# A change to a kernel

A Trainium2 kernel in Tile. Each change is traced through the code before it is run; then its result is given, and at the end why.

## The inputs

From the reference program:

~~~python
D_MODEL = 1024
BATCH = 1
SEQ = 512
DEPTH = 2
N_META = 16
N_MIXERS = 2
EXPAND = 2
D_INNER = EXPAND * D_MODEL
RMS_EPS = 1e-6
N_RWKV_LAYERS = (DEPTH + 1) // 2
N_MLA_LAYERS = DEPTH // 2
RWKV_HEAD = 64
RWKV_HEADS = D_INNER // RWKV_HEAD
DECAY_LORA = 64
AAA_LORA = 64
RWKV_WIDTHS = (D_INNER, D_INNER, D_INNER, D_INNER, DECAY_LORA, AAA_LORA)
N_LERP = len(RWKV_WIDTHS)
RWKV_IN = sum(RWKV_WIDTHS)
GN_EPS = 64e-5
MLA_HEADS = 16
QK_NOPE = 128
QK_ROPE = 64
V_HEAD = 128
Q_LORA = 512
KV_LORA = 256
MLA_IN = Q_LORA + KV_LORA + QK_ROPE + D_INNER
ROPE_THETA = 10000.0
Q_BLOCK = 128
kernel_name = "hybrid_rwkv7_mla_meta_sandwich"
_drawn_inputs = setup_inputs
def setup_inputs(seed: int = 0) -> dict:
    key = jax.random.key(seed)
    ks = jax.random.split(key, 24)
    f32 = jnp.float32
    nrm = lambda k, shape, s: jax.random.normal(k, shape, f32) * s
    NR, NM = N_RWKV_LAYERS, N_MLA_LAYERS
    return {
        "x": nrm(ks[0], (BATCH, SEQ, D_MODEL), 1.0),
        "meta_tokens": nrm(ks[1], (N_META, D_MODEL), 1.0),
        "norm_pre": 1.0 + nrm(ks[2], (DEPTH, D_MODEL), 0.02),
        "norm_post": 1.0 + nrm(ks[3], (DEPTH, D_MODEL), 0.02),
        "rwkv_mu": jax.random.uniform(ks[4], (NR, N_LERP, D_MODEL), f32),
        "rwkv_w_in": nrm(ks[5], (NR, D_MODEL, RWKV_IN), D_MODEL ** -0.5),
        "rwkv_w0": -2.0 + nrm(ks[6], (NR, D_INNER), 0.5),
        "rwkv_w2": nrm(ks[7], (NR, DECAY_LORA, D_INNER), 0.5 * DECAY_LORA ** -0.5),
        "rwkv_a0": nrm(ks[8], (NR, D_INNER), 0.1),
        "rwkv_a2": nrm(ks[9], (NR, AAA_LORA, D_INNER), 0.5 * AAA_LORA ** -0.5),
        "rwkv_k_k": 0.85 + nrm(ks[10], (NR, D_INNER), 0.05),
        "rwkv_k_a": 1.0 + nrm(ks[11], (NR, D_INNER), 0.05),
        "rwkv_r_k": nrm(ks[12], (NR, D_INNER), 0.1),
        "rwkv_ln_w": 1.0 + nrm(ks[13], (NR, D_INNER), 0.02),
        "rwkv_ln_b": nrm(ks[14], (NR, D_INNER), 0.02),
        "rwkv_w_out": nrm(ks[15], (NR, D_INNER, D_MODEL), D_INNER ** -0.5),
        "mla_w_in": nrm(ks[16], (NM, D_MODEL, MLA_IN), D_MODEL ** -0.5),
        "mla_q_norm": 1.0 + nrm(ks[17], (NM, Q_LORA), 0.02),
        "mla_w_q_up": nrm(ks[18], (NM, Q_LORA, MLA_HEADS * (QK_NOPE + QK_ROPE)), Q_LORA ** -0.5),
        "mla_kv_norm": 1.0 + nrm(ks[19], (NM, KV_LORA), 0.02),
        "mla_w_kv_up": nrm(ks[20], (NM, KV_LORA, MLA_HEADS * (QK_NOPE + V_HEAD)), KV_LORA ** -0.5),
        "mla_w_out": nrm(ks[21], (NM, D_INNER, D_MODEL), D_INNER ** -0.5),
    }
def setup_inputs(seed=0):
    import zlib
    import numpy as np
    out = dict(_drawn_inputs(seed))
    spreads = {}
    factors = {'rwkv_k_k': 3.247,
     'rwkv_ln_w': 2.969,
     'mla_q_norm': 5.321,
     'mla_kv_norm': 3.479,
     'rwkv_ln_b': 3.634}
    for name, (base, spread) in spreads.items():
        noise = np.random.default_rng([zlib.crc32(name.encode()), seed]).standard_normal(out[name].shape)
        drawn = base * np.exp(spread * noise) if base else spread * noise
        out[name] = __import__('jax').numpy.asarray(drawn.astype(out[name].dtype))
    for name, factor in factors.items():
        out[name] = (out[name] * factor).astype(out[name].dtype)
    return out
~~~

## The kernel

This version passes the check below. Parts that the changes do not touch are left out, as marked.

~~~python
from contextlib import ExitStack
import concourse.bass as bass
import concourse.tile as tile
from concourse import mybir
F32 = mybir.dt.float32
F32R = mybir.dt.float32r
F16 = mybir.dt.float16
AF = mybir.ActivationFunctionType
ALU = mybir.AluOpType
PSUM = bass.MemoryType.PSUM
D = 1024
DI = 2048
T = 528
NM = 16
KT = 8
NP = 16
HT = 264
# ... lines 18 to 20 left out
class Par:
# ... lines 22 to 24 left out
    def add(cls, name, w):
# ... lines 26 to 32 left out
):
    Par.add(_n, _w)
class Places:
    prior = {}
    def __init__(self, pool, bufs):
        self.pool, self.bufs, self.rings = pool, bufs, {}
    def tile(self, shape, dt, name, tag=None):
        t = self.pool.tile(list(shape), dt, name=name, tag=tag or name)
        ring = self.rings.setdefault(tag or name, [])
        if len(ring) >= self.bufs:
            Places.prior[t.tensor.name] = ring[-self.bufs]
        ring.append(t.tensor.name)
        return t
class K:
# ... lines 47 to 52 left out
    def pool(self, name, bufs, space=None, ctx=None):
        kw = {} if space is None else {"space": space}
        return Places((ctx or self.ctx).enter_context(self.tc.tile_pool(name=name, bufs=bufs, **kw)), bufs)
    def consts(self):
# ... lines 57 to 59 left out
        self.ones, self.ident, self.center = (cp.tile([128, 128], F32, name=n) for n in ("ones", "ident", "center"))
# ... lines 61 to 64 left out
        for i, (name, x) in enumerate((("eps_gn", GN_EPS), ("one", 1.0), ("eps_rms", RMS_EPS))):
# ... lines 66 to 68 left out
    def load(self, nc):
        nc.sync.dma_start(self.par, self.a["par"])
        yield
        nc.sync.dma_start(self.ident, self.a["cst"][:, 0:128])
# ... lines 73 to 76 left out
        nc.vector.tensor_scalar(self.omka, self.par[:, o : o + w], -1.0, 1.0, ALU.mult, ALU.add)
        nc.vector.tensor_copy(self.bones, self.center)
        nc.vector.scalar_tensor_tensor(self.center, self.center, -1.0 / 64, self.ident, ALU.mult, ALU.add)
# ... lines 80 to 83 left out
    def split(self, hi, lo, x):
        nc = self.nc
        nc.scalar.activation(hi, x, AF.Copy)
        nc.vector.tensor_tensor(lo, x, hi, ALU.subtract)
HALVES = ((0, HT), (HT, T))
class Later:
    def __init__(self, flow, name):
        self.flow, self.name = flow, name
    def __getattr__(self, method):
        def note(*args, **kw):
            self.flow.note(self.name, method, args, kw)
# ... lines 95 to 101 stand in the diff
        self.tensor, self.vector, self.scalar = Later(self, "tensor"), Later(self, "vector"), Later(self, "scalar")
        self.gpsimd, self.sync = Later(self, "gpsimd"), Later(self, "sync")
        self.step = []
        self.free = {"tensor": 0.6, "vector": 0.6, "scalar": 0.6, "gpsimd": 0.6, "sync": 0.18}
        self.ready = {}
        self.ring, self.before, self.closed, self.read = {}, {}, {}, {}
# ... lines 108 to 110 left out
        self.events = set()
        self.waiting, self.done = [], False
        self.cut = {}
    def psum(self, pool, shape, name, tag, bufs):
        t = pool.tile(list(shape), F32, name=name, tag=tag)
        r = self.ring.setdefault(tag, [])
        if len(r) >= bufs:
            self.before[t.tensor.name] = r[len(r) - bufs]
        r.append(t.tensor.name)
        return t
    def note(self, eng, method, args, kw):
        aps = [x for x in list(args) + list(kw.values()) if isinstance(x, bass.AP)]
        if not aps:
            self.step.append(Op(eng, (method, args, kw), 1.3, set(), set(), set(), set()))
# ... lines 125 to 132 left out
        if eng == "tensor" and self.step and self.step[-1].eng == "tensor":
            op = self.step[-1]
            op.calls.append(call)
# ... lines 136 to 139 left out
        else:
            self.step.append(Op(eng, call, cost, outs, set(names), {x.tensor.name for x in ins if x.space == PSUM}, banks))
    def later(self, stage):
        self.waiting.append(stage)
    def takers(self):
        while True:
# ... lines 146 to 148 left out
            yield from self.waiting.pop(0)
    def keys(self, x):
        name = x.tensor.name
        cut = self.cut.get(name)
        if cut is None:
# ... lines 154 to 156 left out
        return [(name, i) for i in range(2) if (o < cut, e >= cut)[i]]
    def event(self, key):
        self.step[-1].events.append(key) if self.step else self.events.add(key)
    def last(self, t):
        self.step[-1].closes.append(t.tensor.name)
    def until(self, *keys):
        return lambda: all(k in self.events for k in keys)
# ... lines 164 to 226 left out
    def issue(self, step, i, t):
        op = step.pop(i)
# ... lines 229 to 258 left out
        if op.events:
            if step:
                step[-1].events += op.events
            else:
                self.events.update(op.events)
    def hungry(self, t):
        i = int(t / self.TICK)
        need = 1.05 * self.BUSY - self.columns.get(i, 0)
        rate = 2.2e3 if self.columns.get(i - 1, 0) >= self.BUSY else 1.15e3
        spare = (i + 1) * self.TICK - t - need / rate
        return need > 0 and -0.2 < spare < self.SPARE
    def run(self, stages):
        stages = [[g, None, None] for g in stages]
        while True:
            best, known = None, len(self.events)
            for i, s in enumerate(stages):
# ... lines 275 to 292 left out
                    if s[1] is None:
                        continue
                for j in range(len(s[1])):
# ... lines 296 to 303 stand in the diff
                continue
            if best is None:
                assert all(s[0] is None and s[1] is None for s in stages), [
# ... lines 307 to 312 left out
class Op:
    def __init__(self, eng, call, cost, outs, ins, reads, banks):
        self.eng, self.calls, self.cost, self.outs, self.ins, self.reads, self.banks = eng, [call], cost, outs, ins, reads, banks
        self.events, self.closes = [], []
        self.wide = eng == "tensor" and cost[0][2] >= 256
def bc(m, n):
    return m.unsqueeze(1).to_broadcast([m.shape[0], n, m.shape[1]])
def chunks(t):
    return t[:, NM:T].rearrange("p (c t) -> p c t", t=64), t[:, 0:NM]
H0, H1 = slice(0, 64), slice(64, 128)
class Layer0:
    def __init__(self, g, cx, flow, feed):
# ... lines 325 to 332 left out
        self.st = {}
        nc = g.nc
        self.masks = m = self.l[1].tile([128, 10, 64], F16, name="masks", tag="masks")
        self.mI, self.mS = m[:, 0, :], m[:, 1, :]
        self.mL = [m[:, 2 + i, :] for i in range(6)]
        self.mQ, self.id16 = m[:, 8, :], m[:, 9, :]
    def tl(self, bufs, shape, tag, dt=F32):
        return self.l[bufs].tile(list(shape), dt, name=self.g.nm(tag), tag=tag)
    def psum(self, tag, cols, bufs):
        return self.flow.psum(self.g.banks[tag], (128, cols), self.g.nm(tag), tag, bufs)
    def one(self):
        return self.psum("pw", 512, 4)
# ... lines 345 to 347 left out
    def headsum(self, x, high, low, eng):
# ... lines 349 to 351 left out
        eng.tensor_tensor(lo, x, hi, ALU.subtract)
        yield
        out = [(q, v, slice(b, e)) for (q, v), (b, e) in zip(self.two(), HALVES)]
# ... lines 355 to 365 left out
            yield
            nc.vector.tensor_copy(self.masks[:, 5 * i : 5 * i + 5], raw.rearrange("p (m t) -> p m t", t=64))
            yield
# ... lines 369 to 377 stand in the diff
            xs.append(wide[2 * k + 1][:, 0:T])
            nc.sync.dma_start(xs[k], a["xt"][k])
            nc.vector.memset(self.u[k][:, 0:1], 0.0)
# ... lines 381 to 383 left out
        self.dx = xs
        self.place()
        part = [tl(1, (128, T), "P"), tl(1, (128, T), "gx")]
        nc.scalar.preload_act_table_set(EXP_LN)
        for k in range(KT):
            if k < 2:
                nc.scalar.activation(part[k], xs[k], AF.Square)
            else:
                sq = tl(1, (128, T), ("c", "a")[k % 2])
                nc.scalar.activation(sq, xs[k], AF.Square)
                yield
                (nc.gpsimd if k in (3, 5) else nc.vector).tensor_tensor(part[k % 2], part[k % 2], sq, ALU.add)
# ... lines 396 to 408 left out
        for k in range(KT):
# ... lines 410 to 412 left out
            nc.gpsimd.tensor_tensor(self.dx[k], u[:, :T], u[:, 1:], ALU.subtract)
            nc.event(("u", k))
            yield
        self.places += [self.spare, tl(1, (128, T), "ysq", F32R)]
        nc.event("u")
        yield
# ... lines 419 to 429 stand in the diff
        late = {1: ("lora", 4), 0: ("lora", 5)}
        pools = {4: g.xkp, 5: g.xrp, 1: g.xkp, 0: g.xrp}
        yield self.flow.until("norm")
        for c in (2, 4, 5, 3, 1, 0):
            if c in late:
                yield self.flow.until(late[c])
            for k in range(lane, KT, 2):
                yield self.flow.until("u" if k == KT - 1 else ("u", k))
                xc = tl(1, (128, T), ("sq", "inv")[lane])
                nc.vector.scalar_tensor_tensor(xc, self.dx[k], g.p(f"mu{c}", k), self.u[k][:, 1:], ALU.mult, ALU.add)
                yield
                if c == 3:
                    h, l = tl(2, (128, T), "k", F32R), tl(2, (128, T), "r", F32R)
                    nc.scalar.activation(h, xc, AF.Copy)
                    nc.vector.tensor_tensor(l, xc, h, ALU.subtract)
# ... lines 445 to 448 left out
                if c == 2:
                    h, l = self.places[2 * k], self.places[2 * k + 1]
# ... lines 451 to 453 left out
                nc.vector.tensor_tensor(l, xc, h, ALU.subtract)
# ... lines 455 to 457 left out
        nc.event(("lerps", lane))
        yield
    def order(self):
        o = [("v", j) for j in range(NP)]
        i, j, n = ORDER
        s = o[:i] + [("lora", 4)] + o[i:j] + [("lora", 5)] + o[j:n]
# ... lines 464 to 467 left out
    def units(self):
        base = {"v": 32, "k": 16, "r": 0, "g": 48, "lora": 60}
        o = self.order()
        for x, i in [(x, i) for i in range(2) for x in o[:3]] + [(x, i) for x in o[3:] for i in range(2)]:
            self.feed.add((x, i), self.g.a["wr"][base[x[0]] + x[1]][:, 512 * i : 512 * i + 512], 3)
        self.feed.third([u[0] for u in self.feed.units[0][:AHEAD]], lambda: self.tl(1, (128, 512), "X1"))
    def gemm(self):
        o, flow = self.order(), self.flow
        yield self.flow.until(("x", 2, 0))
        yield from self.multiply(o[:3], ("pg", "pw", "pw"))
        for n, x in enumerate(o[3:]):
            kind, j = x
            early = kind == "lora" or n % 2 and (kind == "v" or kind == "g" and ("within", NP - 1, 1) in flow.events and (j < 10 or ("finish", NP - 1) in flow.events))
# ... lines 481 to 485 left out
    def multiply(self, group, where):
        g, nc, flow = self.g, self.nc, self.flow
        outs = []
        for w in where:
            outs.append(self.two(w))
# ... lines 491 to 520 left out
    def out_k(self, p, out):
        if p >= 2:
            yield self.flow.until(("prepare", p - 2))
        o = self.st.setdefault(p, {})["k"] = self.tl(2, (128, T), "k")
        self.evacuate(o, out)
        yield
    def out_r(self, p, out):
        o = self.st[p]["r"] = self.tl(2, (128, T), "r")
# ... lines 529 to 531 left out
    def out_lora(self, c, out):
        nc, tl = self.nc, self.tl
        full = tl(1, (128, T), "P")
# ... lines 535 to 538 left out
        st = self.lora[c]
        nc.vector.tensor_copy(st[H0], hi[H0])
        nc.vector.tensor_tensor(st[H1], full[H1], hi[H1], ALU.subtract)
        nc.event(("lora", c))
        yield
    def decays(self, lane):
        g, nc, tl, flow = self.g, self.nc, self.tl, self.flow
        if lane == 0:
            m = self.rmask = tl(1, (128, 9 * 64), "X0", F16)[:, 0:T]
# ... lines 548 to 554 stand in the diff
            return t
        raw = read(lane)
        yield flow.until(("lora", 4), ("lora", 5), ("lerps", 0), ("lerps", 1))
        for j in range(lane, NP, 2):
            whi, wlo = (tl(1, (128, 256), t, F32R) for t in names[1:3])
            nc.scalar.activation(whi, raw, AF.Copy)
            nc.vector.tensor_tensor(wlo, raw, whi, ALU.subtract)
# ... lines 562 to 565 left out
            for i, (c, name) in enumerate(((4, "w0"), (5, "a0"))):
                out = self.two()
                ws = slice(i * 128, (i + 1) * 128)
# ... lines 569 to 575 stand in the diff
                    o = tl(2, (128, T), "o")
                    nc.vector.tensor_tensor_scan(o, self.rmask, s, 0.0, ALU.mult, ALU.add)
                    s = o
                nc.sync.dma_start((g.d_c, g.d_a)[i][j], s)
                yield
        if lane:
# ... lines 582 to 598 left out
    def out_g(self, p, out):
        g, nc, tl = self.g, self.nc, self.tl
        if p < 8:
            x, s = (g.xrp.tile([128, T], F32, name=g.nm("gx"), tag=f"x{z}{p}") for z in "hl")
        else:
            x = tl(1, (128, T), ("sq", "inv")[p % 2])
        self.evacuate(x, out)
# ... lines 606 to 612 stand in the diff
        yield
        nc.scalar.activation(s, s, AF.Exp, scale=-1.0)
        (nc.gpsimd if p < 8 else nc.vector).tensor_tensor(s, s, x, ALU.mult)
        self.later.append((p, s))
        nc.event(("silu", p))
        yield
    def gate(self):
        g, nc, tl = self.g, self.nc, self.tl
        ys = []
        yield self.flow.until(("prepare", NP - 1))
        for p in range(NP):
            for i in range(len(ys) + p, min(p + 2, NP)):
                yield self.flow.until(("finish", i))
                ys.append(tl(2, (128, T), "k"))
# ... lines 627 to 629 left out
            _, s = self.later.pop(0)
            y = ys.pop(0)
# ... lines 632 to 641 left out
            nc.vector.tensor_tensor(l, y, h, ALU.subtract)
            if p < 8 or p >= NP - 2:
                nc.event(("Y", p))
# ... lines 645 to 650 left out
    def place_y(self, p):
        g = self.g
        pool, k = (g.xrp, p) if p < 8 else (g.xkp, p - 8)
        g.Y[p] = [pool.tile([128, T], F32R, name=g.nm("y"), tag=f"x{z}{k}") for z in "hl"]
        return g.Y[p]
    def reload(self):
        g, nc = self.g, self.nc
        for p in range(8, NP - 2):
# ... lines 659 to 661 left out
            nc.event(("Y", p))
            yield
    def prepare(self):
        g, nc, tl = self.g, self.nc, self.tl
        yield self.flow.until(("lerps", 0), ("lerps", 1), "decays2")
        for p in range(NP):
            c = tl(1, (128, T), "c")
            at = tl(1, (128, T), "a")
# ... lines 670 to 679 stand in the diff
            k, r = s["k"], s["r"]
            sq = tl(1, (128, T), "sq")
            nc.scalar.activation(sq, k, AF.Square, scale=g.p("k_k", p))
            yield
            sums = yield from self.headsum(sq, "inv", "P", nc.gpsimd)
            inv = tl(1, (128, T), "inv")
            for q, v, ts in sums:
                nc.vector.tensor_scalar(inv[:, ts], v, 1e-24, None, ALU.max)
                nc.last(q)
            yield
            nc.scalar.activation(inv, inv, AF.Ln)
            nc.scalar.activation(inv, inv, AF.Exp, scale=-0.5)
            yield
            P = tl(1, (128, 9, 65), "P")
            nc.gpsimd.memset(P[:, :, 0:1], 1.0)
            cm, c0 = chunks(c)
            nc.scalar.activation(P[:, 1:9, 1:65], cm, AF.Exp, scale=-KAPPA)
            nc.scalar.activation(P[:, 0, 1 : NM + 1], c0, AF.Exp, scale=-KAPPA)
# ... lines 698 to 700 left out
            PC = s["PC"] = tl(4, (128, 9), "PC")
            nc.gpsimd.tensor_copy(PC[:, 0:1], P[:, 0, NM : NM + 1])
            nc.gpsimd.tensor_copy(PC[:, 1:9].unsqueeze(2), P[:, 1:9, 64:65])
            yield
            tmp = tl(1, (128, T), "sq")
            nc.gpsimd.tensor_scalar(tmp, at, g.p("k_a", p), g.omka[:, p : p + 1], ALU.mult, ALU.add)
# ... lines 707 to 711 left out
            kk = inv
            nc.vector.scalar_tensor_tensor(kk, k, g.p("k_k", p), inv, ALU.mult, ALU.mult)
            if p >= 1:
                yield self.flow.until(("sides", p - 1), ("products", p - 1))
            if p == 2:
                yield self.flow.until(("v", NP - 1))
# ... lines 718 to 730 stand in the diff
                    nc.vector.tensor_tensor(KB[hs, 1:9, z, :], xm[hs], ym[hs], ALU.mult)
                    nc.gpsimd.tensor_tensor(KB[hs, 0, z, 0:NM], x0[hs], y0[hs], ALU.mult)
                    yield
            xm, x0 = chunks(kk)
            for hs, z, eng in ((H0, 0, nc.vector), (H1, 1, nc.gpsimd)):
                eng.tensor_tensor(ALR[hs, 1:9, z, :], xm[hs], P[hs, 1:9, 0:64], ALU.mult)
# ... lines 737 to 746 stand in the diff
            yield
            for q, v, ts in (yield from self.headsum(r, "P", "inv", nc.gpsimd)):
                nc.vector.tensor_tensor(r[:, ts], v, vx[:, ts], ALU.mult)
                nc.last(q)
            nc.sync.dma_start(g.d_b[p], r)
            nc.event(("prepare", p))
            yield
    def within(self):
        for p in range(NP):
# ... lines 756 to 763 stand in the diff
    def sides(self):
        for p in range(NP):
            yield self.flow.until(("prepared", p))
            if p == 1:
                yield self.flow.until(("v", NP - 1))
            if p >= 2:
                yield self.flow.until(("recur", p - 2))
            yield from self.side(p)
    def blocks(self):
# ... lines 773 to 780 left out
        self.Lb = self.tl(1, (128, 9, 128), "Lb", F16)
        nc.gpsimd.memset(self.Lb, 0.0)
# ... lines 783 to 785 left out
        for lv in range(4):
            nc.gpsimd.memset(self.X[lv], 0.0)
            for hs in (H0, H1):
# ... lines 789 to 794 stand in the diff
            yield from self.blocks()
            for n in ("Tm", "Mh", "Q"):
                setattr(self, n, self.tl(1, (128, 9, 64), n, F16))
            for t in (self.Tm, self.Mh, self.Q):
                flow.cut[t.tensor.name] = CUT * 64
            for t in (self.Mb, self.Qb, self.Lb, *self.X):
                flow.cut[t.tensor.name] = CUT * 128
            flow.cut[self.Xs.tensor.name] = CUT * 32
            flow.events.add("blocks")
        yield flow.until("blocks")
        for p in range(NP):
            yield flow.until(("products", p))
            yield from self.inverse(p, lane)
    def products(self, p):
        g, nc, tl = self.g, self.nc, self.tl
# ... lines 810 to 822 stand in the diff
            qs = [self.one() for _ in range(2)]
# ... lines 824 to 830 stand in the diff
                    nc.vector.tensor_tensor(dst, src, bc(m, 4), ALU.mult)
                    if n == 2:
                        nc.last(qs[i])
                    yield
        gm = []
# ... lines 836 to 842 stand in the diff
                nc.vector.tensor_tensor(dst, src.rearrange("p c t -> p (c t)"), m[:, 0:NM], ALU.mult)
            nc.last(q)
# ... lines 845 to 851 stand in the diff
        s = self.st[p]
        KB, vx = s["KB"], s["vx"]
        SV = s["SV"] = tl(2, (128, 9, 2, 64), "SV")
        KBt = s["KBt"] = tl(2, (128, 9, 128), "KBt")
        nc.gpsimd.memset(SV[H0, 0, 0, :], 0.0)
        nc.gpsimd.memset(SV[H1, 0, 1, :], 0.0)
        def swap(out, t0):
            for hs, other in ((H0, H1), (H1, H0)):
# ... lines 860 to 869 stand in the diff
        qv = q.rearrange("p (c t) -> p c t", t=64)
        for c in range(8):
            swap(qv[:, c, :], NM + 64 * c)
            if c % 4 == 3:
                yield
        nc.scalar.activation(SV[H0, 1:9, 1, :], qv[H0], AF.Copy)
# ... lines 876 to 883 stand in the diff
                nc.tensor.transpose(qv[:, i, :], KB[:, c + i + 1].rearrange("p s t -> p (s t)"), g.ident)
            yield
            nc.scalar.activation(KBt[:, c + 1 : c + 5, :], qv, AF.Copy)
            nc.last(q)
            yield
        nc.event(("sides", p))
        yield
    def inverse(self, p, lane):
# ... lines 892 to 904 stand in the diff
            nc.vector.tensor_tensor(Qb[hs, :, hs], Mb[hs, :, hs], bc(self.mQ[hs], nn), ALU.mult)
        yield
        def product(rhs, *lhs, n=64):
            q = self.one()
            qv = q[:, 0 : nn * n].rearrange("p (c t) -> p c t", t=n)
            for ci in range(nn):
                for i, l in enumerate(lhs):
                    nc.tensor.matmul(qv[:, ci, :], l[:, ci, :], rhs(ci), start=(i == 0), stop=(i == len(lhs) - 1))
            return q, qv
        def half(v, b, i):
            return v.rearrange("p (c o b) -> p c o b", o=2, b=b)[:, :, i, :]
        flat = lambda t: t.rearrange("p c t -> p (c t)")
        I = self.id16
        q, v = product(lambda ci: I, Mb)
        nc.vector.tensor_tensor(Tm, v, bc(self.mL[0], nn), ALU.mult)
        nc.last(q)
        yield
        for lv in range(1, 6):
            b = 1 << lv
            x = self.Xs[:, c0:c1]
            x4 = x.rearrange("p c (g b) -> p c g b", b=b)
            m = half(self.mL[lv], b, 0)
            q, v = product(lambda ci: half(Tm[:, ci, :], b, 0), Mb, n=32)
            nc.vector.tensor_tensor(x4, v.rearrange("p c (g b) -> p c g b", b=b),
                                    m.unsqueeze(1).to_broadcast([128, nn, 32 // b, b]), ALU.mult)
            nc.last(q)
            if lv < 5:
                X = self.X[lv - 1][:, c0:c1]
                for hs in (H0, H1):
                    nc.scalar.activation(X[hs, :, hs].rearrange("p c (g o b) -> p c g o b", o=2, b=b)[:, :, :, 0, :], x4[hs], AF.Copy)
            yield
            q, v = product(lambda ci: x[:, ci, :], Qb, n=32)
            nc.scalar.activation(half(flat(Tm), b, 0), v.rearrange("p c (g b) -> p (c g) b", b=b), AF.Copy)
# ... lines 938 to 941 left out
            q, v = product(lambda ci: half(Qb[:, ci, :], b, 1), X)
            nc.scalar.activation(half(flat(Qb), b, 1), v.rearrange("p c (g b) -> p (c g) b", b=b), AF.Copy)
# ... lines 944 to 947 left out
        q, v = product(lambda ci: Tm[:, ci, :], Mb, Lb)
        yield
        for hs in (H0, H1):
            nc.scalar.activation(Tb[hs, :, hs], Tm[hs], AF.Copy)
        for hs in (H0, H1):
            nc.vector.tensor_tensor(Eb[hs, :, hs], bc(self.id16[hs], nn), v[hs], ALU.subtract)
        nc.last(q)
        yield
        q, v = product(lambda ci: I, Tb)
# ... lines 957 to 965 stand in the diff
    def chunk(self, p, ci, small, xs, y, taken):
        nc, tl = self.nc, self.tl
        s = self.st[p]
        ALR, SV, KBt, MR = (s[x] for x in ("ALR", "SV", "KBt", "MR"))
        PC = s["PC"][:, ci : ci + 1]
        n = NM if ci == 0 else 64
        heads = ((H0, 0), (H1, 1))
# ... lines 973 to 978 stand in the diff
        nc.vector.tensor_copy(xs[H0], own(x, 0))
        nc.scalar.activation(xs[H1], own(x, 1), AF.Copy)
        if ci < 8:
# ... lines 982 to 999 stand in the diff
        yield
        if ci < 8:
            x = small()[:, 0:128]
# ... lines 1003 to 1012 stand in the diff
        taken(v)
        nc.event(("chunk", p, ci))
        yield
    def recur(self):
        nc, tl = self.nc, self.tl
        for p in range(NP):
            yield self.flow.until(("chunk", p, 0))
            Y = self.st[p]["Y"]
            small = lambda: self.psum("pc", 512, 1)
            for cs in ((1, 2, 3, 4), (5, 6, 7)):
                yp = self.psum("py", 512, 1)
                for i, ci in enumerate(cs):
                    if ci == CUT:
                        yield self.flow.until(("within", p, 1))
                    def taken(y):
                        if ci == cs[-1]:
                            n = 64 * len(cs)
                            t0 = NM + 64 * (cs[0] - 1)
                            yv = yp[:, 0 : 2 * n].rearrange("p (c s t) -> p c s t", s=2, t=64)
                            for h, hs in enumerate((H0, H1)):
                                nc.scalar.activation(Y[hs, t0 : t0 + n].rearrange("p (c t) -> p c t", t=64), yv[hs, :, h, :], AF.Copy)
                            nc.last(yp)
                    yield from self.chunk(p, ci, small, tl(2, (128, 64), "xs"), lambda: yp[:, 128 * i : 128 * i + 128], taken)
    def ends(self, ci):
        nc, tl, flow = self.nc, self.tl, self.flow
        for p in range(NP):
            if ci == 0:
                yield flow.until(("within", p, 0), ("sides", p), ("v", NP - 1))
                if p >= 2:
                    yield flow.until(("finish", p - 2))
                self.st[p]["Y"] = tl(2, (128, T), "Y")
            else:
                yield flow.until(("chunk", p, 7))
            Y = self.st[p]["Y"]
            def taken(y):
                n = 64 if ci else NM
                for h, hs in enumerate((H0, H1)):
                    v = y[hs, h * n : h * n + n]
                    if ci == 0:
                        nc.scalar.activation(Y[hs, 0:NM], v, AF.Copy)
                    else:
                        nc.vector.tensor_tensor(Y[hs, T - 64 :], Y[hs, T - 64 :], v, ALU.add)
                if ci:
                    nc.event(("recur", p))
                nc.last(y)
            yield from self.chunk(p, ci, self.one, tl(2, (128, 64), "xs"), lambda: self.one()[:, 0 : 128 if ci else 2 * NM], taken)
    def finish(self):
        g, nc, tl = self.g, self.nc, self.tl
        for p in range(NP):
            yield self.flow.until(("prepare", p))
            yield self.flow.until(("recur", p))
            Y = self.st[p]["Y"]
            sq = tl(1, (128, T), "ysq")
            nc.scalar.activation(sq, Y, AF.Square)
            yield
            rs = None
            for q, v, ts in (yield from self.headsum(sq, "bvl", "gx", nc.gpsimd)):
                if rs is None:
                    rs = tl(1, (128, T), "ysq")
                    bv = tl(1, (128, T), "bvl")
# ... lines 1073 to 1078 left out
            nc.vector.scalar_tensor_tensor(Y, Y, g.p("ln_w", p), rs, ALU.mult, ALU.mult)
            yield
            nc.vector.scalar_tensor_tensor(Y, Y, g.p("ln_b", p), bv, ALU.add, ALU.add)
            nc.sync.dma_start(g.d_yr[p], Y)
            nc.event(("finish", p))
            del self.st[p]
            yield
        nc.event("finished")
    def stages(self):
# ... lines 1088 to 1090 left out
        return [self.finish(), self.recur(), self.ends(8), self.ends(0), self.sides(), self.invert(0), self.invert(1), self.within(), self.prepare(), self.tables(), self.norm(),
                self.lerps(0), self.lerps(1), self.decays(0), self.decays(1)], [self.gate(), self.regate(), self.reload()]
WRAW = 2
AHEAD = 36
ORDER = (5, 6, 14)
CUT = 4
EXP_LN = "natural_log_exp_and_others"
EXP_TANH = "exp_and_others"
class Feed:
    def __init__(self, g, flow, ctx):
        self.g, self.nc, self.flow = g, flow, flow
        self.units, self.raw, self.W = ([], []), {}, {}
        self.held, self.next, self.spare = {}, [0, 0], {}
# ... lines 1104 to 1106 left out
    def add(self, key, src, slots, base=0):
# ... lines 1108 to 1111 left out
        self.units[z].append((key, src, n, self.held.get(n)))
        self.held[n] = key
    def load(self, z):
        nc, flow, units = self.nc, self.flow, self.units[z]
        if z:
            yield flow.until("heads")
        held, n = {}, 0
        yield flow.until("x")
        for u, src, _, _ in units:
# ... lines 1121 to 1123 left out
                raw = lambda: self.rawp[z].tile([128, 512], F32, name=self.g.nm("wraw"), tag="wraw")
            else:
                raw, *events = place
                yield flow.until(*events)
# ... lines 1128 to 1137 left out
    def split(self, z):
        nc, flow = self.nc, self.flow
        for u, _, n, before in self.units[z]:
# ... lines 1141 to 1145 left out
            raw = self.raw.pop(u)
            hi, lo = (self.pools[n].tile([128, 512], F32R, name=self.g.nm("w"), tag=f"w{z}{n}")[:, 0 : raw.shape[1]] for z in "hl")
            nc.scalar.activation(hi, raw, AF.Copy)
            nc.gpsimd.tensor_tensor(lo, raw, hi, ALU.subtract)
# ... lines 1150 to 1153 left out
class Layer1:
# ... lines 1155 to 1163 left out
    def switch(self, cx):
        g, nc, flow = self.g, self.nc, self.flow
        yield flow.until("gemm0", "gated", "finished")
# ... lines 1167 to 1179 left out
        nc.vector.tensor_copy(self.id16, g.ident)
# ... lines 1181 to 1194 left out
        g.wide.close()
# ... lines 1196 to 1203 left out
        nc.event("heads")
# ... lines 1205 to 1218 left out
    def units(self):
        a, add = self.g.a, self.feed.add
        for i in range(4):
            for j in range(3):
                add((("o", j), i), a["wo0"][j, i], 3)
        for j in range(3, KT):
            for i in range(4):
                add((("o", j), i), a["wo0"][j, i], WOUT)
# ... lines 1227 to 1229 left out
        place = lambda: self.tp.tile([128, 512], F32, name=self.g.nm("wraw"), tag="wraw")
# ... lines 1231 to 1254 left out
        nc, flow = self.nc, self.flow
# ... lines 1256 to 1275 left out
    def gemm(self):
        g, nc, flow = self.g, self.nc, self.flow
        Y = g.Y
# ... lines 1279 to 1287 left out
        g.wide = ExitStack()
# ... lines 1289 to 1347 left out
    def out_o(self, j, out):
# ... lines 1349 to 1357 left out
        else:
            sq = self.tp.tile([128, T], F32, name=self.g.nm("sq"), tag=f"sq{j % 2}")
# ... lines 1360 to 1363 left out
    def out_half(self, j, h, out):
# ... lines 1365 to 1369 left out
        sq = self.tp.tile([128, HT], F32, name=self.g.nm("sqh"), tag=f"sqh{j}{h}")
# ... lines 1371 to 1381 left out
    def chain(self, h):
        g, nc, flow = self.g, self.nc, self.flow
# ... lines 1384 to 1396 left out
        for j in range(KT):
# ... lines 1398 to 1401 left out
            sq = self.tp.tile([128, HT], F32, name=g.nm("sqn"), tag=f"sqn{h}{j % 2}")
# ... lines 1403 to 1426 left out
    def latent_kv(self):
        g, nc, flow = self.g, self.nc, self.flow
        yield flow.until("latents")
        raw, sq = [self.sg(8 + j) for j in range(2)], [self.sg(2 + j) for j in range(2)]
# ... lines 1431 to 1463 left out
        g, nc, flow = self.g, self.nc, self.flow
# ... lines 1465 to 1483 left out
    def latent_q(self):
        g, nc, flow = self.g, self.nc, self.flow
        raw, sq = [], []
# ... lines 1487 to 1521 left out
        nc, flow = self.nc, self.flow
# ... lines 1523 to 1554 left out
        nc, flow = self.nc, self.flow
# ... lines 1556 to 1569 left out
        nc, flow = self.nc, self.flow
# ... lines 1571 to 1582 left out
        nc, flow = self.nc, self.flow
# ... lines 1584 to 1594 left out
        nc, flow = self.nc, self.flow
# ... lines 1596 to 1616 left out
        nc, flow = self.nc, self.flow
# ... lines 1618 to 1626 left out
        nc, flow = self.nc, self.flow
# ... lines 1628 to 1638 left out
        g, nc, flow = self.g, self.nc, self.flow
        self.P = {}
# ... lines 1641 to 1670 left out
                p = self.P[h, i] = self.hp.tile([128, n], F32, name=g.nm("P"), tag=f"P{i}{z}")
# ... lines 1672 to 1678 left out
    def values(self):
        g, nc, flow = self.g, self.nc, self.flow
        for h in range(NP):
# ... lines 1682 to 1708 left out
            for kt in range(1, 5):
                cs = slice(128 * (kt - 1), 512)
# ... lines 1711 to 1723 left out
        g, nc, flow = self.g, self.nc, self.flow
# ... lines 1725 to 1740 left out
        g, nc, flow = self.g, self.nc, self.flow
# ... lines 1742 to 1751 left out
    def out_p(self, j, q):
        g, nc, flow = self.g, self.nc, self.flow
        yield flow.until("parts")
        m = self.m[j] = self.sg(j)[:, 0:512]
        nc.scalar.activation(m, q, AF.Copy, scale=g.p("norm_post1", j))
# ... lines 1757 to 1760 left out
        else:
            sq = self.qk.tile([128, 512], F32, name=g.nm("sq"), tag="kh")
# ... lines 1763 to 1766 left out
    def out_p_half(self, h, q):
# ... lines 1768 to 1771 left out
        sq = self.sums[8, h] = self.qk.tile([128, 256], F32, name=g.nm("sq"), tag="kl")
# ... lines 1773 to 1780 left out
        g, nc, flow = self.g, self.nc, self.flow
# ... lines 1782 to 1811 left out
        g.Y = {}
        flow = Flow(g.nc)
# ... lines 1814 to 1845 left out
def trig():
# ... lines 1847 to 1849 left out
    inv = np.exp(f(-math.log(10000.0)) * np.arange(32, dtype=f) / f(32))
# ... lines 1851 to 1885 left out
    tiles = lambda b, n: b + np.arange(n * 128).reshape(n, 128)
# ... lines 1887 to 1912 left out
~~~

## The check

Each version is built for the chip and then run in the instruction-level simulator with its race detector on. The run must end, and the outputs must be finite and agree with the reference within bounds. A version can fail by a data race, a semaphore race, a deadlock, NaN or inf, wrong values, a read of memory that it has not written, or a refusal by the build. The simulator fills memory that was never written with NaN and refuses most reads of bytes that still belong to an earlier tile. Tile gives a tile its slot at its first write; tiles of one tag take their slots in the order in which the code first writes them, while other ready work may be reordered; a deadlock over slots is found when the kernel is built.

## Change 1, to the kernel above

~~~diff
--- before.py
+++ after.py
@@ -95,7 +95,7 @@
         return note
 class Flow:
     TICK, BUSY = 10.24 / 3, 3060
-    SLACK = 0.0
+    SLACK, DEFER = 0.05, 0.12
     AHEAD, SPARE = 0.25, 0.35
     def __init__(self, nc):
         self.real = nc
@@ -296,8 +296,8 @@
                     t = self.start(s[1], j)
                     if t is None:
                         continue
-                    if s[1][j].wide and self.hungry(t):
-                        t -= self.AHEAD
+                    if s[1][j].wide:
+                        t += -self.AHEAD if self.hungry(t) else 0.0 if "finished" in self.events else self.DEFER
                     if best is None or t < best[0] - (self.SLACK if i > best[1] else -self.SLACK):
                         best = (t, i, j)
             if best is None and len(self.events) > known:
@@ -369,9 +369,9 @@
     def norm(self):
         g, nc, a, tl = self.g, self.nc, self.g.a, self.tl
         wide = []
-        for bufs, tag, n in ((2, "SV", 2), (2, "KBt", 2), (2, "MR", 2), (1, "KB", 2), (3, "ALR", 4), (3, "ALR", 4)):
-            t = tl(bufs, (128, 576 * n), tag)
-            wide += [t[:, 576 * i : 576 * i + 576] for i in range(n)]
+        for bufs, tag, n in ((2, "SV", 2), (2, "KBt", 2), (3, "MR", 2), (1, "KB", 2), (3, "ALR", 3), (3, "ALR", 3), (1, "vx", 1), (1, "M", 1)):
+            t = tl(bufs, (128, 576 * n if n > 1 else T + 1), tag)
+            wide += [t[:, 576 * i : 576 * i + T + 1] for i in range(n)]
         xs, self.u = [], []
         for k in range(KT):
             self.u.append(wide[2 * k][:, 0 : T + 1])
@@ -419,11 +419,11 @@
     def place(self):
         tl, R = self.tl, F32R
         wide = []
-        for bufs, tag, n in ((2, "SV", 2), (2, "KBt", 2), (2, "MR", 2), (3, "ALR", 4), (2, "Qf", 2), (2, "Qf", 2)):
+        for bufs, tag, n in ((2, "SV", 2), (2, "KBt", 2), (3, "MR", 2), (3, "MR", 2), (3, "ALR", 3), (2, "Qd", 2), (2, "Qd", 2)):
             t = tl(bufs, (128, 576 * n), tag, R)
             wide += [t[:, 576 * i : 576 * i + T] for i in range(n)]
-        self.lora = {4: wide.pop(10), 5: wide.pop(10)}
-        self.places = wide + [tl(1, (128, T), "bvl", R), tl(2, (128, T), "Y", R)]
+        self.lora = {4: wide.pop(11), 5: wide.pop(11)}
+        self.places = wide + [tl(2, (128, T), "Y", R)]
         self.spare = tl(2, (128, T), "Y", R)
     def lerps(self, lane):
         g, nc, tl = self.g, self.nc, self.tl
@@ -548,7 +548,7 @@
             nc.gpsimd.memset(m, 1.0)
             nc.gpsimd.memset(m[:, 0:1], 0.0)
             nc.gpsimd.memset(m[:, NM:T].rearrange("p (c t) -> p c t", t=64)[:, :, 0:1], 0.0)
-        names = (("Tm", "Q", "Lb", "P"), ("Mh", "c", "a", "KB"))[lane]
+        names = (("Tm", "Q", "Lb", "P", "sq"), ("Mh", "c", "a", "KB", "inv"))[lane]
         def read(j):
             t = tl(1, (128, 256), names[0])
             nc.sync.dma_start(t, g.a["w2a2"][j])
@@ -569,7 +569,7 @@
                 for (q, o), (b, e) in zip(out, HALVES):
                     nc.tensor.matmul(o, whi[:, ws], self.lora[c][:, b:e], start=True, stop=False)
                     nc.tensor.matmul(o, wlo[:, ws], self.lora[c][:, b:e], start=False, stop=True)
-                s = tl(*((1, (128, T), names[3]), (2, (128, T), "vx"))[i])
+                s = tl(1, (128, T), names[3 + i])
                 self.evacuate(s, out, AF.Sigmoid, bias=g.p(name, j))
                 yield
                 if i == 0:
@@ -606,7 +606,7 @@
         yield
         if p >= 8:
             yield self.flow.until(("gate", p - 2) if p >= 10 else ("sides", NP - 1), ("prepare", NP - 1))
-            s = tl(2, (128, T), "vx")
+            s = tl(1, (128, T), ("vx", "KB")[p % 2])
         nc.scalar.activation(s, x, AF.Exp, scale=-1.0)
         yield
         nc.scalar.activation(s, s, AF.Ln, bias=g.one)
@@ -670,10 +670,10 @@
             nc.sync.dma_start(c, g.d_c[p])
             nc.sync.dma_start(at, g.d_a[p])
             yield
-            if p >= 2:
-                yield self.flow.until(("sides", p - 2))
+            if p >= 1:
+                yield self.flow.until(("sides", p - 1), ("prepare", p - 1))
             yield self.flow.until(("v", p))
-            vx = tl(2, (128, T), "vx")
+            vx = tl(1, (128, T), "vx")
             nc.sync.dma_start(vx, g.d_v[p])
             yield self.flow.until(("project", p))
             s = self.st[p]
@@ -718,13 +718,10 @@
             if p >= 3:
                 yield self.flow.until(("recur", p - 3))
             KB = s["KB"] = tl(1, (128, 9, 2, 64), "KB")
-            ALR = s["ALR"] = tl(3, (128, 9, 4, 64), "ALR")
+            ALR = s["ALR"] = tl(3, (128, 9, 3, 64), "ALR")
             nc.gpsimd.memset(KB[:, 0, :, NM:64], 0.0)
-            nc.gpsimd.memset(ALR[:, 0, 0:2, NM:64], 0.0)
-            yield
-            for hs, z in ((H0, 3), (H1, 2)):
-                nc.gpsimd.memset(ALR[hs, :, z, :], 0.0)
-                yield
+            nc.gpsimd.memset(ALR[:, 0, :, NM:64], 0.0)
+            yield
             for x, y, s0 in ((tmp, IP, 1), (kk, at, 0)):
                 (xm, x0), (ym, y0) = chunks(x), chunks(y)
                 for hs, z in ((H0, s0), (H1, 1 - s0)):
@@ -737,10 +734,9 @@
                 nc.gpsimd.tensor_tensor(ALR[hs, 0, z, 0:NM], x0[hs], P[hs, 0, 0:NM], ALU.mult)
                 yield
             xm, x0 = chunks(r)
-            for hs, z in ((H0, 2), (H1, 3)):
-                nc.vector.tensor_tensor(ALR[hs, 1:9, z, :], xm[hs], P[hs, 1:9, 1:65], ALU.mult)
-                nc.gpsimd.tensor_tensor(ALR[hs, 0, z, 0:NM], x0[hs], P[hs, 0, 1 : NM + 1], ALU.mult)
-                yield
+            nc.vector.tensor_tensor(ALR[:, 1:9, 2, :], xm, P[:, 1:9, 1:65], ALU.mult)
+            nc.gpsimd.tensor_tensor(ALR[:, 0, 2, 0:NM], x0, P[:, 0, 1 : NM + 1], ALU.mult)
+            yield
             s["vx"] = vx
             nc.vector.scalar_tensor_tensor(r, r, g.p("r_k", p), tmp, ALU.mult, ALU.mult)
             nc.event(("prepared", p))
@@ -756,8 +752,8 @@
             yield self.flow.until(("prepared", p))
             if p == 1:
                 yield self.flow.until(("v", NP - 1))
-            if p >= 2:
-                yield self.flow.until(("recur", p - 2))
+            if p >= 3:
+                yield self.flow.until(("recur", p - 3))
             yield from self.products(p)
             self.nc.event(("products", p))
             yield
@@ -789,6 +785,10 @@
                 nc.vector.tensor_copy(self.X[lv][hs, :, hs], bc(self.id16[hs], 9))
                 yield
         self.Xs = self.l[1].tile([128, 9, 32], F16, name="Xs", tag="Xs")
+        self.Qd, self.Sd = [], [self.tl(1, (128, 128), f"Sd{i}") for i in range(3)]
+        for t in self.Sd:
+            nc.gpsimd.memset(t, 0.0)
+        yield
     def invert(self, lane):
         flow = self.flow
         if lane == 0:
@@ -810,13 +810,11 @@
         s = self.st[p]
         KB, ALR, vx = s["KB"], s["ALR"], s["vx"]
         mI, mS = self.mI, self.mS
-        MR = s["MR"] = tl(2, (128, 9, 2, 64), "MR")
-        M = s["Qf"] = tl(2, (128, 9, 128), "Qf")
-        self.flow.cut[M.tensor.name] = CUT * 128
+        MR = s["MR"] = tl(3, (128, 9, 2, 64), "MR")
+        M = s["M"] = tl(1, (128, 9, 64), "M")
+        self.flow.cut[M.tensor.name] = CUT * 64
         nc.gpsimd.memset(MR[:, 0, :, NM:64], 0.0)
-        for hs, other in ((H0, H1), (H1, H0)):
-            nc.gpsimd.memset(M[hs, :, other], 0.0)
-            nc.gpsimd.memset(M[hs, 0, hs.start + NM : hs.stop], 0.0)
+        nc.gpsimd.memset(M[:, 0, NM:64], 0.0)
         flat = lambda t: t.rearrange("p s t -> p (s t)")
         for c0 in (1, 5):
             cs = slice(c0, c0 + 4)
@@ -824,7 +822,7 @@
             qv = [q.rearrange("p (c s t) -> p c s t", c=4, t=64) for q in qs]
             for j in range(4):
                 for i, hs in enumerate((H0, H1)):
-                    nc.tensor.matmul(qv[i][:, j, :, :], flat(KB[hs, c0 + j]), ALR[hs, c0 + j, i:4:2, :], start=True, stop=True)
+                    nc.tensor.matmul(qv[i][:, j, :, :], flat(KB[hs, c0 + j]), ALR[hs, c0 + j, i : 3 : 2 - i, :], start=True, stop=True)
             yield
             for i in range(2):
                 for n, (dst, src, m) in enumerate(self.masked(i, M, MR, ALR, cs, qv[i])):
@@ -836,7 +834,7 @@
         for i, hs in enumerate((H0, H1)):
             q = self.one()
             gm.append((q, q[:, 0 : 2 * NM].rearrange("p (s t) -> p s t", t=NM)))
-            nc.tensor.matmul(gm[i][1], flat(KB[hs, 0]), ALR[hs, 0, i:4:2, 0:NM], start=True, stop=True)
+            nc.tensor.matmul(gm[i][1], flat(KB[hs, 0]), ALR[hs, 0, i : 3 : 2 - i, 0:NM], start=True, stop=True)
         yield
         for i, (q, v) in enumerate(gm):
             for dst, src, m in self.masked(i, M, MR, ALR, 0, v.unsqueeze(1), NM):
@@ -845,7 +843,7 @@
         yield
     def masked(self, i, M, MR, ALR, cs, qv, n=64):
         hs, other = ((H0, H1), (H1, H0))[i]
-        return ((M[hs, cs, hs.start : hs.start + n], qv[hs, :, 0, :], self.mS[hs]), (MR[:, cs, i, 0:n], qv[:, :, 1, :], self.mI),
+        return ((M[hs, cs, 0:n], qv[hs, :, 0, :], self.mS[hs]), (MR[:, cs, i, 0:n], qv[:, :, 1, :], self.mI),
                 (ALR[other, cs, i, 0:n], qv[other, :, 0, :], self.mS[other]))
     def side(self, p):
         g, nc, tl = self.g, self.nc, self.tl
@@ -860,10 +858,8 @@
                 nc.tensor.matmul(out[other], vx[hs, t0 : t0 + 64], g.center[hs, hs], start=True, stop=True)
         q = self.one()
         swap(q[:, 0:64], 0)
-        nc.tensor.transpose(q[:, 128:256], KB[:, 0].rearrange("p s t -> p (s t)"), g.ident)
         nc.scalar.activation(SV[H0, 0, 1, :], q[H0, 0:64], AF.Copy)
         nc.scalar.activation(SV[H1, 0, 0, :], q[H1, 0:64], AF.Copy)
-        nc.scalar.activation(KBt[:, 0, :], q[:, 128:256], AF.Copy)
         nc.last(q)
         yield
         q = self.one()
@@ -876,8 +872,18 @@
         yield
         nc.scalar.activation(SV[H1, 1:9, 0, :], qv[H1], AF.Copy)
         nc.last(q)
-        yield
+        yield self.flow.until(("products", p))
+        PC = s["PC"]
         for c in (0, 4):
+            n = (slice(0, 5), slice(5, 9))[c // 4]
+            nc.gpsimd.tensor_tensor(KB[:, n], KB[:, n], PC[:, n].unsqueeze(2).unsqueeze(3).to_broadcast([128, n.stop - n.start, 2, 64]), ALU.mult)
+            yield
+            if c == 0:
+                q = self.one()
+                nc.tensor.transpose(q[:, 0:128], KB[:, 0].rearrange("p s t -> p (s t)"), g.ident)
+                nc.scalar.activation(KBt[:, 0, :], q[:, 0:128], AF.Copy)
+                nc.last(q)
+                yield
             q = self.one()
             qv = q.rearrange("p (c t) -> p c t", t=128)
             for i in range(4):
@@ -892,13 +898,12 @@
         nc = self.nc
         c0, c1 = ((0, CUT), (CUT, 9))[lane]
         nn = c1 - c0
-        M = self.st[p]["Qf"][:, c0:c1]
+        M = self.st[p]["M"][:, c0:c1]
         Mb, Qb, Lb, Mh, Tm, Q = (t[:, c0:c1] for t in (self.Mb, self.Qb, self.Lb, self.Mh, self.Tm, self.Q))
+        nc.scalar.activation(Mh, M, AF.Copy)
+        yield
         for hs in (H0, H1):
-            nc.scalar.activation(Mh[hs], M[hs, :, hs], AF.Copy)
-        yield
-        for hs in (H0, H1):
-            nc.gpsimd.tensor_tensor(Lb[hs, :, hs], M[hs, :, hs], Mh[hs], ALU.subtract)
+            nc.gpsimd.tensor_tensor(Lb[hs, :, hs], M[hs], Mh[hs], ALU.subtract)
             nc.vector.tensor_tensor(Mb[hs, :, hs], Mh[hs], bc(self.id16[hs], nn), ALU.add)
             yield
         for hs in (H0, H1):
@@ -957,9 +962,21 @@
         nc.scalar.activation(Q, v, AF.Copy)
         nc.last(q)
         yield
+        if p >= 2:
+            yield self.flow.until(("recur", p - 2))
+        if p == 1:
+            yield self.flow.until(("v", NP - 1))
+        if p < 2 and p == len(self.Qd):
+            t = self.tl(2, (128, 9, 128), "Qd")
+            self.flow.cut[t.tensor.name] = CUT * 128
+            self.Qd.append(t)
+            for hs, other in ((H0, H1), (H1, H0)):
+                nc.gpsimd.memset(t[hs, :, other], 0.0)
+            yield
+        Qd = self.st[p]["Qd"] = self.Qd[p % 2]
         q, v = product(lambda ci: Q[:, ci, :], Eb)
         for hs in (H0, H1):
-            nc.vector.scalar_tensor_tensor(M[hs, :, hs], v[hs], -1.0, Q[hs], ALU.mult, ALU.subtract)
+            nc.vector.scalar_tensor_tensor(Qd[hs, c0:c1, hs], v[hs], -1.0, Q[hs], ALU.mult, ALU.subtract)
         nc.last(q)
         nc.event(("within", p, lane))
         yield
@@ -973,6 +990,7 @@
         flat = lambda t: t.rearrange("p s t -> p (s t)")
         def own(x, h, n=64):
             return x[(H0, H1)[h], h * n : h * n + n]
+        state = lambda i: self.Sd[0 if i == 1 else 1 + i % 2]
         q = small()
         x = q[:, 0:128]
         nc.tensor.matmul(x, flat(ALR[:, ci, 0:2]), flat(SV[:, ci]), start=True, stop=True)
@@ -982,18 +1000,15 @@
             nc.last(x)
         if ci:
             v = y() if ci < 8 else q[:, 128:256]
-            nc.tensor.matmul(v, flat(SV[:, ci]), flat(ALR[:, ci, 2:4]), start=True, stop=(ci == 8))
+            Sd = state(ci)
+            nc.tensor.matmul(v, Sd, ALR[:, ci, 2, :].unsqueeze(1).to_broadcast([128, 2, 64]), start=True, stop=(ci == 8))
             if ci == 8:
                 for hs, h in heads:
                     nc.scalar.activation(s["Y"][hs, T - 64 :], own(v, h), AF.Copy)
                 nc.last(q)
-            if ci < 8:
-                sd = tl(2, (128, 64), "sd")
-                for hs, h in heads:
-                    nc.gpsimd.tensor_tensor(sd[hs], SV[hs, ci, h, :], PC[hs].to_broadcast([64, 64]), ALU.mult)
         yield
         x = small()[:, 0:64]
-        nc.tensor.matmul(x, s["Qf"][:, ci, :], xs, start=True, stop=True)
+        nc.tensor.matmul(x, s["Qd"][:, ci, :], xs, start=True, stop=True)
         for hs, h in heads:
             nc.scalar.activation(SV[hs, ci, h, :], x[hs], AF.Copy)
         nc.last(x)
@@ -1003,10 +1018,12 @@
             nc.tensor.matmul(x, KBt[:, ci, :], flat(SV[:, ci]), start=True, stop=True)
             for hs, h in heads:
                 if ci:
-                    nc.vector.scalar_tensor_tensor(SV[hs, ci + 1, h, :], own(x, h), PC[hs], sd[hs], ALU.mult, ALU.add)
+                    nc.vector.scalar_tensor_tensor(SV[hs, ci + 1, h, :], Sd[hs, hs], PC[hs], own(x, h), ALU.mult, ALU.add)
                 else:
-                    nc.vector.tensor_scalar(SV[hs, ci + 1, h, :], own(x, h), PC[hs], None, ALU.mult)
+                    nc.vector.tensor_copy(SV[hs, 1, h, :], own(x, h))
             nc.last(x)
+            for hs, h in heads:
+                nc.gpsimd.tensor_copy(state(ci + 1)[hs, hs], SV[hs, ci + 1, h, :])
         if ci in (0, 8):
             v = y()
         nc.tensor.matmul(v, flat(SV[:, ci]), MR[:, ci, :, 0:n], start=(ci in (0, 8)), stop=True)
~~~

### Trace

1. Hunks in order.
- `Flow`: `SLACK` 0.05, new `DEFER` 0.12, applied to wide matmuls in `run`.
- `norm`: `wide` now comes from SV, KBt, MR, KB, ALR×2 (3 pieces each), vx, M.
- `place`: SV, KBt, MR×2, ALR(3), Qd×2; lora at index 11; bvl dropped.
- `decays`: second result in tags sq/inv instead of vx.
- `out_g`: vx/KB alternating.
- `prepare`: vx has one slot; ALR has three planes; r fills one plane on all partitions.
- `within`: waits `recur(p-3)`.
- `blocks`: `Sd0..2` zeroed, `Qd` list.
- `products`/`masked`: M is compact (128,9,64); MR has 3 slots.
- `side`: KB is scaled by PC before the transposes.
- `inverse`: result goes to `Qd[p % 2]`.
- `chunk`: `Sd` carries the state block-diagonally; `sd` is gone.

2. `norm` count: 2+2+2+2+3+3+1+1 = 16, which is `2*KT`. For k=7, `u[7]` is the vx tile and `xs[7]` the M tile. `u` needs T+1 = 529 columns, and `576 * n if n > 1 else T + 1` gives exactly 529. A piece at offset 576·i ends at 576·i+529, inside the tile. Do the holders get reused too soon? vx is next written in `prepare`, after `("lerps", 0), ("lerps", 1)`; M is written in `products(0)`, later still. Decays no longer touches vx. This closes.

3. `place`: pieces are SV 0–1, KBt 2–3, MR 4–7, ALR 8–10, Qd 11–14. `wide.pop(11)` twice takes the first Qd tile whole; 13 remain, plus Y makes 14, plus `self.spare` and ysq makes 16, matching `places[2*k+1]` at k=7. Slots: MR holds norm plus two places, so 3; `products(0)` takes norm's slot, p=1 waits `("v", NP - 1)`, p=3 waits `recur(0)`. ALR holds two in norm and one in place; p=0 and p=1 take norm's, p=2 waits `("v", NP - 1)`. Qd: p=0 takes the lora slot, freed once "decays2" is passed, and p=1 waits for v. These close without a cycle.

4. Decays tags: lane 0 uses P then sq, lane 1 KB then inv. `lerps` uses sq/inv for `xc`, but `yield flow.until(("lora", 4), ("lora", 5), ("lerps", 0), ("lerps", 1))` comes first, and `prepare` waits "decays2". Each lane has its own tag.

5. vx with one slot: `prepare(p)` waits `("sides", p - 1), ("prepare", p - 1)`. The readers are `swap` in `side` and the product with r at the end of `prepare`, both covered. In `out_g`, p=8 takes vx and p=9 KB after `sides(15)`, `prepare(15)`; p=10 waits gate(8). KB's other reader, `products(15)`, precedes `sides(15)` because `side` now waits `("products", p)`. Could that new wait form a ring? `products` waits `prepared(p)` and `recur(p-3)`; `prepared(p)` waits only sides of p-1. No ring.

6. ALR planes: `i : 3 : 2 - i` is 0:3:2 → {0,2} for i=0, and 1:3:1 → {1,2} for i=1. Each matmul contracts only `hs`, so plane 2 serves both heads. Chunk 0 padding: `memset(ALR[:, 0, :, NM:64], 0.0)` covers all three planes. Planes 0 and 1 get kk on their own head and the `masked` result on the other, so `flat(ALR[:, ci, 0:2])` is fully written and contiguous.

7. M: columns 16–63 of chunk 0 are memset; rows 16–63 come from KB's zero padding through the product. `Mh` and `M` have equal shape [128,nn,64]. M has one slot, yet `products(p)` has no direct wait on `inverse(p-1)`. Can it overtake? `prepared(p)` needs `sides(p-1)` and, for p≥3, `recur(p-3)`; `inverse(p-1)` reads M in its first steps, as soon as the lane has finished p-2. Overtaking needs a lane still inside p-2 after a whole `side(p-1)` and most of `prepare(p)`. Two rounds of work separate them, so it is unlikely but not excluded by an event. `Places.prior` also records the predecessor, though its use is not printed.

8. PC folding. Before: new state = (x + …)·PC. Now `KB[:, n] * PC` is done first, then `Sd * PC + own(x, h)`; with KBt scaled these are the same sum. The slices 0:5 and 5:9 cover what is transposed: chunk 0 and 1–4, then 5–8. The PC broadcast is 128×n×2×64, equal to KB's shape. For chunk 0 the plain copy of x is right, since PC is already in KBt. The op is on GpSimd with SBUF operands only.

9. `Sd` as stationary: off-diagonal blocks are zeroed in `blocks`, before "blocks" is set. Output rows of head h, columns h·64.., see only `Sd[hs, hs]` against r of `hs`; the zero-step broadcast of the moving operand fills both column blocks, and `own` in chunk 8, `yv[hs, :, h, :]` in chunks 1 to 7, picks the wanted one. The accumulating MR matmul keeps its flags. `scalar_tensor_tensor` has one PSUM tensor, x, and SBUF `Sd`; the Trainium skill's PSUM page permits at most one PSUM tensor input, so it is legal. The GpSimd copies read SV, not PSUM.

10. `Sd` reuse between heads. `state(1)`=Sd0, `state(2)`=Sd1, `state(3)`=Sd2, …, `state(8)`=Sd1. Inside one p, chunk 7 reads Sd2 and writes Sd1, last read by chunk 6. Across p: `chunk(p+1,0)` writes Sd0, which `chunk(p,1)` reads. `chunk(p+1,0)` needs `finish(p-1)`, well after `recur` has moved to p, and it also needs `within(p+1,0)`, so chunk (p,1) is far ahead.

11. Harder: `chunk(p,8)` in `ends(8)` reads Sd1 in its first step, while `recur` goes straight on to `chunk(p+1,1)`, whose third step writes `state(2)`=Sd1. No event orders the two. Chunk 8 becomes ready at `("chunk", p, 7)`, the same moment, and reads in step one; the write comes after two dependent matmul/evacuation rounds and a third matmul. Chunk 8 would have to be held several microseconds by its `self.one()` slot, and the four pw slots mostly turn over quickly in `inverse` and `products`. Gemm takes pw only for `early` groups. The choice of order lies in `start`, which is left out; the printed margin favours the read.

12. Qd: `inverse(p)` waits `recur(p-2)` before rewriting `Qd[p % 2]`, so its readers are done. `p == len(self.Qd)` lets the first lane at p create it; both memsets touch only off-diagonal blocks, which later writes never disturb. A reader gets there only after a further product and the `("within", p, 0)` event.

13. Space, bytes per partition: ALR −6912, vx about −2112, sd −512; MR +4608, M +2304, Sd +1536. The net is about −1.1 KiB, so no overflow follows. `DEFER` and `SLACK` only change the choice order.

14. Weighing: algebra, shapes, tag counts and waits close. What remains is order by timing, not by event: Sd1 between chunk 8 and the next head's chunk 1 (wrong values), then the single M slot (deadlock). Neither is shown to happen. The riskiest access is the copy into `state(2)`; what favours it is that chunk 8's read stands in its first step after `("chunk", p, 7)`. A pass is the forecast.

Verdict before the run: it passes the check (chance of passing: 73 in 100).

### Result

The version passed the check.

## Why change 1 passed

A near version deadlocked:

~~~text
DeadlockException: Deadlock detected!
Tile Qd_1043_4649 (needed by I-4661, InstMemset from kernel.py::231) is waiting for a slot of tag 'Qd' of pool 'b2' (bufs=2); all of that tag's slots are held by Qd_771_3125, Qd_899_3873.
Tile wraw_1050_4688 (needed by I-4698, InstDMACopy from kernel.py::231) is waiting for a slot of tag 'wraw' of pool 'wraw' (bufs=2); all of that tag's slots are held by wraw_1021_4532, wraw_999_4411.
If the tiles on a line above must be live at the same time, raise bufs= for their tag or give some of them another tag.
  line 1923, in kernel: with tile.TileContext(nc) as tc:
~~~

From that version to this one:

~~~diff
--- before.py
+++ after.py
@@ -965,5 +965,7 @@
         if p >= 2:
             yield self.flow.until(("recur", p - 2))
-        if p == len(self.Qd):
+        if p == 1:
+            yield self.flow.until(("v", NP - 1))
+        if p < 2 and p == len(self.Qd):
             t = self.tl(2, (128, 9, 128), "Qd")
             self.flow.cut[t.tensor.name] = CUT * 128
~~~

The riskiest place is who owns the two `Qd` slots. The list must end with two tiles, since every later use is `self.Qd[p % 2]`. The line that keeps this is `if p < 2 and p == len(self.Qd):`.

The near version tested only `p == len(self.Qd)`. With two tiles made, p=2 equals the length, so a third is created and first written by the memset. Yet p=2 still writes `self.Qd[0]`, and later heads go on using both old tiles, behind GpSimd work that `manual_schedule` keeps after the memset, so neither is released before a wait that only their release can end. The message matches: `Qd_1043_4649`, needed by an InstMemset, waits while `Qd_771_3125` and `Qd_899_3873` hold both slots. Their numbers lie 128 apart, so they are likely the tiles of p=0 and p=1, not the consecutive pair from `place`. The `wraw` line is likely a consequence: its readers include a GpSimd subtract behind the blocked memset.

The added `("v", NP - 1)` wait guards p=1 against lerp data still in `place`'s second `Qd` tile, but the same wait in `within`, ahead of `products(1)`, already does that; the near version apparently got past p=1 without the added one. The deciding rule, bufs slots held until the last use, comes from the message and the code.

On a chip. No chip run of this version is shown, and a pass in the simulator leaves that open.

The trace in hindsight. The forecast was right. Step 12 reached the deciding lines but quoted "`p == len(self.Qd)`" without `p < 2`, and never tested p=2; the real risk stayed unexamined.

Step 5, "waits only sides of p-1", is false: `prepare` also waits `("products", p - 1)`, `("v", p)`, `("project", p)` and `recur(p-3)`; still no ring. Step 10, "needs `finish(p-1)`", fails for p=0: `ends(0)` waits only `if p >= 2`. Step 11, "Gemm takes pw only for `early` groups", is false: `multiply(o[:3], ("pg", "pw", "pw"))` names `pw` for two of the first three products, before any `early` test.

Steps 7, 10 and 11 rested on timing and the left-out `start`. The pass shows that the single M slot did not deadlock and that Sd reuse gave no wrong values in this schedule; no event orders them.

To carry over. When tiles are created lazily into a list and then reused by index modulo the slot count, run the creating condition at the first index past the slot count and check that it is false.
